# A change to a kernel

A Trainium2 kernel in raw Bass. Each change is traced through the code before it is run; then its result is given, and at the end why.

## The inputs

From the reference program:

~~~python
D_MODEL = 1024
BATCH = 1
SEQ = 1024
DEPTH = 2
CHUNK = 64
HEAD_DIM = 64
A_Q_HEADS = 8
A_KV_HEADS = 2
A_WINDOW = 128
A_WINDOW_CHUNKS = A_WINDOW // CHUNK
B_HEADS = 8
SB_BLOCK = 128
C_HEADS = 16
C_LEFT_CHUNKS = 8
C_REL_CLIP = 256
C_REL_SIZE = (CHUNK - 1) + C_REL_CLIP + 1
T5_BUCKETS = 32
T5_MAX_DIST = 128
N_GROUPS = 4
EXPERTS_PER_GROUP = 8
N_EXPERTS = N_GROUPS * EXPERTS_PER_GROUP
D_EXPERT = 512
MOE_TOP_K = 2
MOE_BLOCK = 128
DEEPNORM_ALPHA = (2 * DEPTH) ** 0.25
DEEPNORM_BETA = (8 * DEPTH) ** -0.25
LN_EPS = 1e-5
NEG_INF = -1e30
N_EVEN = (DEPTH + 1) // 2
N_ODD = DEPTH // 2
A_Q_W = A_Q_HEADS * HEAD_DIM
A_KV_W = A_KV_HEADS * HEAD_DIM
B_W = B_HEADS * HEAD_DIM
AB_SPLIT_SIZES = (A_Q_W, A_KV_W, A_KV_W, B_W, B_W, B_W)
AB_IN = sum(AB_SPLIT_SIZES)
AB_OUT = A_Q_W + B_W
C_W = C_HEADS * HEAD_DIM
kernel_name = "hybrid_swa_stickbreak_chunkattn_hmoe"
_drawn_inputs = setup_inputs
def setup_inputs(seed: int = 0) -> dict:
    key = jax.random.key(seed)
    ks = jax.random.split(key, 18)
    f32 = jnp.float32
    nrm = lambda k, shape, sc: jax.random.normal(k, shape, f32) * sc
    return {
        "x": nrm(ks[0], (BATCH, SEQ, D_MODEL), 1.0),
        "ab_w_in": nrm(ks[1], (N_EVEN, D_MODEL, AB_IN), D_MODEL ** -0.5),
        "ab_w_out": nrm(ks[2], (N_EVEN, AB_OUT, D_MODEL), AB_OUT ** -0.5 * DEEPNORM_BETA),
        "ab_sinks": nrm(ks[3], (N_EVEN, A_Q_HEADS), 0.5),
        "t5_bias": nrm(ks[4], (T5_BUCKETS, A_Q_HEADS), 0.5),
        "c_w_in": nrm(ks[5], (N_ODD, D_MODEL, 3 * C_W), D_MODEL ** -0.5),
        "c_w_out": nrm(ks[6], (N_ODD, C_W, D_MODEL), C_W ** -0.5 * DEEPNORM_BETA),
        "c_rel_bias": nrm(ks[7], (N_ODD, C_HEADS, C_REL_SIZE), 0.5),
        "ln_gain": 1.0 + nrm(ks[8], (DEPTH, 2, D_MODEL), 0.02),
        "ln_bias": nrm(ks[9], (DEPTH, 2, D_MODEL), 0.02),
        "moe_w_group": nrm(ks[10], (DEPTH, D_MODEL, N_GROUPS), D_MODEL ** -0.5),
        "moe_b_group": nrm(ks[11], (DEPTH, N_GROUPS), 0.01),
        "moe_w_router": nrm(ks[12], (DEPTH, N_GROUPS, D_MODEL, EXPERTS_PER_GROUP), D_MODEL ** -0.5),
        "moe_b_router": nrm(ks[13], (DEPTH, N_GROUPS, EXPERTS_PER_GROUP), 0.01),
        "moe_w_gate": nrm(ks[14], (DEPTH, N_EXPERTS, D_MODEL, D_EXPERT), D_MODEL ** -0.5),
        "moe_w_up": nrm(ks[15], (DEPTH, N_EXPERTS, D_MODEL, D_EXPERT), D_MODEL ** -0.5),
        "moe_w_down": nrm(ks[16], (DEPTH, N_EXPERTS, D_EXPERT, D_MODEL), D_EXPERT ** -0.5 * DEEPNORM_BETA),
    }
def setup_inputs(seed=0):
    import zlib
    import numpy as np
    out = dict(_drawn_inputs(seed))
    spreads = {}
    factors = {'ab_sinks': 25.416,
     'c_rel_bias': 2.957,
     'moe_b_group': 17.033,
     'moe_b_router': 7.258,
     't5_bias': 2.956}
    for name, (base, spread) in spreads.items():
        noise = np.random.default_rng([zlib.crc32(name.encode()), seed]).standard_normal(out[name].shape)
        drawn = base * np.exp(spread * noise) if base else spread * noise
        out[name] = jnp.asarray(drawn.astype(out[name].dtype))
    for name, factor in factors.items():
        out[name] = (out[name] * factor).astype(out[name].dtype)
    return out
~~~

## The kernel

This version passes the check below. Parts that the changes do not touch are left out, as marked.

~~~python
import math
from contextlib import ExitStack
import numpy as np
import concourse.bass as bass
import concourse.mybir as mybir
F32 = mybir.dt.float32
F32R = mybir.dt.float32r
BF16 = mybir.dt.bfloat16
I32 = mybir.dt.int32
ALU = mybir.AluOpType
ACT = mybir.ActivationFunctionType
AX = mybir.AxisListType
P = 128
SEQ = 1024
D = 1024
TILES = SEQ // P
CH = D // P
DH = 64
BANK = 512
CHUNK = 64
ALPHA = 4 ** 0.25
LN_EPS = 1e-5
NEG = -1e30
# ... lines 24 to 32 left out
SLOT_W = 4096
KB = 256
AT_X_HI, AT_X_LO, AT_ROWS, AT_WORK = 0, 32, 64, 96
# ... lines 36 to 51 left out
        self.kv, self.kv_from, self.spread = kv, kv_from, spread
# ... lines 53 to 58 left out
        self.m, self.pair = m, pair
# ... lines 60 to 65 left out
class Layer:
    def __init__(self, pairs, first, fills):
        self.pairs = pairs
        self.steps = TILES * len(pairs)
        self.jobs = [Job(m, pairs[n]) for m, n in first]
# ... lines 71 to 79 left out
        halves += [(i, g) for i in range(self.first, len(self.jobs)) for g in range(2)]
        self.nth = {half: n for n, half in enumerate(halves)}
        self.nth_split = {}
        for i, g in halves:
            if self.jobs[i].m != V:
# ... lines 85 to 87 left out
        for i, j in enumerate(self.jobs):
            so_far[self.slot[i]] += 16 * len(j.cols)
            self.landed.append(so_far[self.slot[i]])
        self.pieces = []
        for pair, jobs in zip(pairs, self.fills):
            todo = [(i, g, part) for i in jobs for g in range(2) for part in range(2)]
# ... lines 94 to 99 left out
        for s in range(self.steps):
            pair, t = self.at(s)
            own = {"low": count}
            if t == 0 and (V, pair.n) in self.index:
                own["values"] = count + 1
            if pair.blocks[t] > 4:
                own["high"] = count + 1
            count += len(own)
            self.group.append(own)
    def at(self, s):
        return self.pairs[s // TILES], s % TILES
    def groups_to(self, s):
        return max(self.group[s].values()) + 1
    def needed(self, n):
        return max(self.nth[self.index[Q, n], 1], self.nth[self.index[K, self.pairs[n].kv_from], 1]) + 1
    def before(self, n):
        same = [o.n for o in self.pairs[:n] if o.kv == self.pairs[n].kv]
# ... lines 117 to 137 left out
class Chain:
    def __init__(self, eng, sem, base=0):
        self.eng, self.sem, self.base, self.n = eng, sem, base, 0
    def link(self, ins):
        self.n += 1
        ins.then_inc(self.sem, 1)
        self.eng.wait_ge(self.sem, self.base + self.n)
def build(nc, x, ab_w_in, ab_w_out, ab_sinks, t5_bias, c_w_in, c_w_out, c_rel_bias, ln_gain, ln_bias,
          moe_w_group, moe_b_group, moe_w_router, moe_b_router, moe_w_gate, moe_w_up, moe_w_down, out):
    ctx = ExitStack()
    with ctx:
        def sb(name, shape, dt=F32):
            return ctx.enter_context(nc.sbuf_tensor(name, shape, dt))
        x1_dram = nc.dram_tensor("x1_rows", [SEQ, D], F32).ap()
        x2_dram = nc.dram_tensor("x2_rows", [SEQ, D], F32).ap()
# ... lines 153 to 160 left out
        psum = ctx.enter_context(nc.psum_tensor("psum", [P, 8 * BANK], F32))
        def bank(b, n=1):
            return psum[:, b * BANK:(b + n) * BANK]
# ... lines 164 to 168 left out
        plan = sb("plan", [P, EXTRA + 2], I32)
# ... lines 170 to 180 left out
        def place(kb, elements, dt=F32):
            names[0] += 1
            assert kb * 1024 + elements * (2 if dt == BF16 else 4) <= ARENA_KB * 1024
            return nc.alloc_sbuf_tensor_at(f"arena_{names[0]}", [P, elements], dt, offset=arena0 + int(kb * 1024))[:]
        class Pen:
            def __init__(self, kb):
                self.kb = kb
            def __call__(self, elements, dt=F32):
                a = place(self.kb, elements, dt)
                self.kb += (elements + 7) // 8 * 8 / KB
                return a
        x_hi = place(AT_X_HI, CH * SEQ, F32R).rearrange("p (c t) -> p c t", c=CH)
        x_lo = place(AT_X_LO, CH * SEQ, F32R).rearrange("p (c t) -> p c t", c=CH)
        rows_all = place(AT_ROWS, TILES * D).rearrange("p (t d) -> p t d", t=TILES)
        line_c = place(AT_WORK + 52, LINE_C)
        line_a = place(AT_WORK + 56, LINE_A)
# ... lines 197 to 201 left out
        def lasting_sems(*names):
            return [ctx.enter_context(nc.semaphore(n)) for n in names]
# ... lines 204 to 215 left out
        w_raw = [place(AT_WORK + 4 * m, CH * P) for m in range(3)]
# ... lines 217 to 221 left out
        def fetch_job(eng, layer, i):
            slot = LAYERS[layer].slot[i]
            for c0, w, at in LAYERS[layer].jobs[i].cols:
                eng.dma_start(raw_of(layer, i).rearrange("p (c n) -> p c n", c=CH)[:, :, at:at + w],
                             w_in_of[layer].rearrange("(p c) n -> p c n", c=CH)[:, :, c0:c0 + w]
                             ).then_inc(raw_in[slot], 16)
        first_w_hi = [place(AT_WORK + 89 + 8 * i, CH * P, F32R) for i in range(2)]
        first_w_lo = [place(AT_WORK + 93 + 8 * i, CH * P, F32R) for i in range(2)]
        first_raw = [place(kb, CH * P) for kb in (AT_WORK + 93, AT_WORK + 101, 8)]
        def raw_of(layer, i):
            return first_raw[i] if layer == 1 and i < 3 else w_raw[LAYERS[layer].slot[i]]
        y_chunks = [place(AT_ROWS + 4 * n, SEQ) for n in range(CH)]
        def y_of(layer, n):
            return w_raw[0] if layer == 0 and n == CH - 1 else y_chunks[n]
        out_slots = [place(AT_WORK + 89 + 4 * i, D) for i in range(4)] + w_raw[1:3]
# ... lines 237 to 239 left out
        def fetch_out(sp, layer, c):
            if layer == 0 and c < 4:
                for h in range(2):
                    r0 = c * DH + 256 * h
                    sp.dma_start(out_slots[c][DH * h:DH * (h + 1), :], w_out_of[0][r0:r0 + DH, :]
# ... lines 245 to 251 left out
        def split_hi(act, tile, src):
            return act.copy(tile, src)
        def split_lo(eng, tile, src, high):
            return eng.tensor_tensor(tile, src, high.bitcast(F32), ALU.subtract)
# ... lines 256 to 262 left out
        class Load:
            def __init__(self):
# ... lines 265 to 269 left out
                tab_in, line_ready, ident_ready, turned, hi_kept, lo_kept, sink_in = sems(
                    "tab_in", "line_ready", "ident_ready", "turned", "hi_kept", "lo_kept", "sink_in")
                self.sink_in = sink_in
                self.early = 0
# ... lines 274 to 306 left out
                def scalar(act, split_w, keep_half, first_split):
                    def keep_tile(t):
                        for g in (2 * t, 2 * t + 1):
                            act.wait_ge(turned, g + 1)
                            split_hi(act, cols_of(x_hi, g % 2, g // 2), by_chunk(g % 4)).then_inc(hi_kept, 1)
# ... lines 312 to 330 left out
                def vector(dve, split_w, keep_half):
                    def keep_tile(t):
                        for g in (2 * t, 2 * t + 1):
                            dve.wait_ge(hi_kept, g + 1)
                            split_lo(dve, cols_of(x_lo, g % 2, g // 2), by_chunk(g % 4),
# ... lines 336 to 375 left out
                    turn_tile(6)
                    first_halves(2)
                    turn_tile(7)
                    pe.wait_ge(lo_kept, 2 * TILES)
                self.half_ready = lambda pe: pe.wait_ge(lo_kept, TILES)
                self.sync, self.gpsimd, self.scalar, self.vector, self.tensor = sync, gpsimd, scalar, vector, tensor
        def attention(layer, lead):
            plan = LAYERS[layer]
            n_a = sum(pair.kind == "a" for pair in plan.pairs)
            n_soft = sum(pair.soft for pair in plan.pairs)
            has_b = n_soft < len(plan.pairs)
# ... lines 387 to 403 stand in the diff
                probs_t = [[pen(SEQ) for _ in range(2)] for _ in range(2)]
                left.append([pen(SEQ), place(AT_ROWS + 28, SEQ)])
                floor = place(WK + 8, SEQ)
                assert pen.kb <= WK + 89
                pen = Pen(WK + 60)
                biased = [pen(width + 8) for _ in range(2)]
                probs_a = [[pen(width + 8) for _ in range(2)] for _ in range(2)]
                assert pen.kb <= WK + 68
                pen = Pen(WK + 84.25)
                bias = [[pen(width) for _ in range(2)] for _ in range(2)]
                assert pen.kb <= WK + 89
            else:
# ... lines 416 to 419 left out
                assert pen.kb <= WK + 89
# ... lines 421 to 425 left out
            (hi_ready, lo_ready, proj_done, hi_kept, proj_kept, o_ready, y_kept, bias_ready, dve_seq, pool_seq,
             consts_ready, s_ready0, s_ready1, s_read0, s_read1, low_ready0, low_ready1, e_ready0, e_ready1,
             p_ready0, p_ready1, t_ready0, t_ready1, t_copied0, t_copied1, bias_in0,
             bias_in1) = sems(*[f"{s}_{layer}" for s in (
                 "hi_ready", "lo_ready", "proj_done", "hi_kept", "proj_kept", "o_ready", "y_kept", "bias_ready",
# ... lines 431 to 436 left out
            t_ready, t_copied = (t_ready0, t_ready1), (t_copied0, t_copied1)
            bias_in = (bias_in0, bias_in1)
            B_TURN, B_PROJ, B_OUT = 4, 6, 7
            def need(eng, sem, n):
                if n > 0:
                    eng.wait_ge(sem, n)
            def probs_of(s, h):
                pair, t = plan.at(s)
                if pair.soft:
                    return probs_a[s % 2][h][:, ahead:]
# ... lines 447 to 452 stand in the diff
                start = 2 * h * BANK + (0 if nk <= BANK else BANK - first)
                return start, [(a, first) for a in range(0, nk, first)]
            def score_cols(pair, t, h):
                start, _ = score_pieces(pair, t, h)
                return psum[:, start:start + pair.blocks[t] * P]
            def high(pair, t):
                return pair.blocks[t] > 4
            def job_bank(i, g):
                return bank(6 + plan.nth[i, g] % 2 if i < plan.first else B_PROJ)
            def half_cols(g):
                return slice(g * BANK, (g + 1) * BANK)
            block = open_block()
            @block.sync
            def _(sp):
                def fetch_bias(n):
                    pair = plan.pairs[n]
# ... lines 469 to 477 left out
                lead.sync(sp)
                fetch_bias(0)
                for n in range(len(plan.pairs)):
                    for at, i in enumerate(plan.fills[n]):
                        need(sp, lo_ready, (i if plan.slot[i - 1] == plan.slot[i] else 1) - lead.early)
                        fetch_job(sp, layer, i)
                        if at == 0 and n + 1 < n_soft:
                            fetch_bias(n + 1)
                sp.wait_ge(proj_done, 2 * len(plan.jobs))
# ... lines 487 to 489 left out
            def _(pe):
                def project(i, g, part):
                    steps = ((w_hi[w_slot(i)], x_hi), (w_hi[w_slot(i)], x_lo), (w_lo[w_slot(i)], x_hi))
                    for a in range(12 * part, 12 * part + 12):
                        k, c = a // CH, a % CH
                        if a == 0:
                            n = plan.nth[i, g]
                            need(pe, proj_kept, n - (1 if n <= 2 * plan.first else 0))
                            need(pe, hi_ready, i + 1 - lead.early)
                            if i == 0 and g == 0:
                                lead.half_ready(pe)
                        if k == 2 and c == 0:
                            need(pe, lo_ready, i + 1 - lead.early)
                        w, xs = steps[k]
                        mm = pe.matmul(job_bank(i, g), w[:, c * P:(c + 1) * P], xs[:, c, half_cols(g)],
                                       start=(a == 0), stop=(a == 23))
                    if part == 1:
                        mm.then_inc(proj_done, 1)
                def scores(s):
                    pair, t = plan.at(s)
                    if t == 0:
                        pe.wait_ge(proj_kept, plan.needed(pair.n))
                    for h in range(2):
                        need(pe, s_read[h], s)
                    b, kv, k0 = pair.n % 2, pair.kv, pair.key0(t)
# ... lines 515 to 526 stand in the diff
                    pair, t = plan.at(s)
                    g = 0 if what == "low" else 1
                    if what == "low":
                        pe.wait_ge(p_ready[h], s + 1)
                    need(pe, t_copied[h], plan.group[s][what])
                    for b in range(4 * g, min(pair.blocks[t], 4 * g + 4)):
                        mm = pe.transpose(bank(B_TURN + h)[:, (b - 4 * g) * P:(b - 4 * g + 1) * P],
                                          probs_of(s, h)[:, b * P:(b + 1) * P], ident[:])
                    mm.then_inc(t_ready[h], 1)
                def turn_values(s, h):
                    pair, _ = plan.at(s)
                    pe.wait_ge(proj_kept, 2 * plan.index[V, pair.n] + 2)
# ... lines 539 to 543 left out
                def apply(s):
                    pair, t = plan.at(s)
# ... lines 546 to 550 left out
                    for b in range(pair.blocks[t]):
                        for h in range(2):
                            mm = pe.matmul(bank(B_OUT)[DH * h:DH * (h + 1), (t % 4) * P:(t % 4 + 1) * P],
                                           v_r[pair.kv][:, (kt + b) * P + DH * h:(kt + b) * P + DH * (h + 1)],
# ... lines 555 to 557 left out
                lead.tensor(pe, project)
# ... lines 559 to 562 left out
                for s in range(plan.steps):
                    pair, t = plan.at(s)
# ... lines 565 to 585 left out
            def keep_turned(eng, copy, s, h, what):
                pair, t = plan.at(s)
# ... lines 588 to 590 left out
                copy(probs_t[s % 2][h][:, a:b], bank(B_TURN + h)[:, 0:b - a]).then_inc(t_copied[h], 1)
            def free_for(eng, i):
                job = plan.jobs[i]
                n = job.pair.n
                if job.m == Q:
                    for h in range(2):
                        need(eng, s_ready[h], TILES * (n - 1))
                elif job.m == K and plan.before(n) is not None:
# ... lines 599 to 601 left out
            def _(act):
                def split_w(i):
                    act.wait_ge(raw_in[plan.slot[i]], raw_before[layer][plan.slot[i]] + plan.landed[i])
                    if i >= plan.first:
                        act.wait_ge(proj_done, plan.nth[i - 2, 1] + 1)
                    act.copy(w_hi[w_slot(i)], raw_of(layer, i)).then_inc(hi_ready, 1)
                def keep_half(i, g):
                    job = plan.jobs[i]
                    b, kv = job.pair.n % 2, job.pair.kv
                    cols = half_cols(g)
                    if job.m != V:
# ... lines 613 to 621 stand in the diff
                    pair, _ = plan.at(s)
                    act.wait_ge(t_ready[h], plan.group[s]["values"] + 1)
                    if plan.before(pair.n) is not None:
                        act.wait_ge(o_ready, TILES * (plan.before(pair.n) + 1))
                    act.copy(v_r[pair.kv][:, half_cols(h)], bank(B_TURN + h)).then_inc(t_copied[h], 1)
                def soft(s, h):
                    pair, t = plan.at(s)
                    nk = pair.blocks[t] * P
                    act.wait_ge(low_ready[h] if pair.kind == "a" else s_read[h], s + 1)
                    if s >= 2:
# ... lines 632 to 635 left out
                def sigmoid(s, h):
                    pair, t = plan.at(s)
# ... lines 638 to 644 left out
                def begin(s):
                    for h in range(2):
                        if plan.at(s)[0].soft:
# ... lines 648 to 650 left out
                lead.scalar(act, split_w, keep_half, lambda: act.wait_ge(lo_ready, 3 - lead.early))
# ... lines 652 to 656 left out
                for s in range(plan.steps):
                    pair, t = plan.at(s)
# ... lines 659 to 662 left out
                    for h in range(2):
                        keep_turned(act, act.copy, s, h, "low")
# ... lines 665 to 667 left out
                    if high(pair, t) and not pair.soft:
                        for h in range(2):
                            keep_turned(act, act.copy, s, h, "high")
# ... lines 671 to 673 left out
            def _(dve):
                chain = Chain(dve, dve_seq)
                def split_w(i):
                    dve.wait_ge(hi_ready, i + 1 - lead.early)
                    split_lo(dve, w_lo[w_slot(i)], raw_of(layer, i), w_hi[w_slot(i)]).then_inc(lo_ready, 1)
                def keep_half(i, g):
                    job = plan.jobs[i]
                    b, kv = job.pair.n % 2, job.pair.kv
                    cols = half_cols(g)
                    if job.m == V:
                        dve.wait_ge(proj_done, plan.nth[i, g] + 1)
# ... lines 685 to 695 stand in the diff
                            for h in range(2):
                                dve.wait_ge(t_ready[h], plan.group[TILES * max(old)]["values"] + 1)
                        if job.pair.soft:
                            dve.tensor_copy(v_t[:, cols], job_bank(i, g)).then_inc(proj_kept, 1)
                        else:
                            value_steps(job.pair, job_bank(i, g), g)
                    if g == 1 and i != plan.first - 1 and plan.first <= i + 2 < len(plan.jobs):
                        split_w(i + 2)
                def value_steps(pair, values, g):
                    a, b = g * BANK, (g + 1) * BANK
                    if g == 0:
# ... lines 707 to 710 left out
                    dve.tensor_tensor(v_t[:, a:b], v_t[:, a:b], values, ALU.subtract).then_inc(proj_kept, 1)
                def lower(s, h):
                    pair, t = plan.at(s)
# ... lines 714 to 729 left out
                def scale(s):
                    pair, t = plan.at(s)
                    for h in range(2):
                        dve.wait_ge(e_ready[h], s + 1)
                        ins = dve.reciprocal(recip[s % 2][h], rowsum[s % 2][h])
                    chain.link(ins)
# ... lines 736 to 738 left out
                def product(s, h):
                    pair, t = plan.at(s)
# ... lines 741 to 748 left out
                    dve.tensor_tensor_scan(left[s % 2][h][:, SEQ - nk:SEQ][:, ::-1], keep[h][:, 0:nk][:, ::-1],
                                           floor[:, SEQ - nk:SEQ][:, ::-1], 1.0, ALU.mult, ALU.max
                                           ).then_inc(p_ready[h], 1)
                def keep_y(s):
                    pair, t = plan.at(s)
# ... lines 754 to 757 left out
                    else:
                        for i in range(4):
                            a = t - 3 + i
                            ins = dve.tensor_scalar(y[:, a * P:(a + 1) * P], bank(B_OUT)[:, i * P:(i + 1) * P],
                                                    last_values[b_of(pair)][:, a:a + 1], None, ALU.add)
                        ins.then_inc(y_kept, 1)
                def begin(s):
                    for h in range(2):
                        if plan.at(s)[0].soft:
# ... lines 767 to 769 left out
                lead.vector(dve, split_w, keep_half)
                if n_a:
                    dve.wait_ge(lead.sink_in, 16)
# ... lines 773 to 776 left out
                if plan.at(0)[0].soft:
                    scale(0)
                split_w(plan.first + 1)
                for s in range(plan.steps):
                    pair, t = plan.at(s)
# ... lines 782 to 785 left out
                    if s + 1 < plan.steps and plan.at(s + 1)[0].soft:
# ... lines 787 to 796 left out
            def _(pool):
                lead.gpsimd(pool)
                chain = Chain(pool, pool_seq)
                for n in range(n_soft):
                    pool.wait_ge(bias_in[n % 2], 32 * (n // 2 + 1))
                    first = CHUNK if n_a else 0
                    for h in range(2):
# ... lines 804 to 806 left out
                        ins = pool.memset(bias[n % 2][h][CHUNK:P, width - first - CHUNK:width], NEG)
                    ins.then_inc(bias_ready, 1)
                if has_b:
                    pool.wait_ge(lo_ready, 3)
                    pool.wait_ge(bias_ready, n_soft)
                    chain.link(pool.memset(floor, 0.0))
                    pool.affine_select(out=floor[:, SEQ - P:SEQ], in_=floor[:, SEQ - P:SEQ],
# ... lines 814 to 841 left out
        AT_W_HI, AT_W_LO = AT_WORK + 12, AT_WORK + 44
        class MixerOut:
            def __init__(self, layer, moe):
                self.layer, self.moe = layer, moe
                n = f"_m{layer}"
                w_hi = place(AT_W_HI, CH * D, F32R).rearrange("p (c n) -> p c n", c=CH)
                w_lo = place(AT_W_LO, CH * D, F32R).rearrange("p (c n) -> p c n", c=CH)
                x_t = place(AT_WORK, D)
                gain_bias = place(AT_WORK + 4, 2 * D).rearrange("p (k n) -> p k n", k=2)
# ... lines 851 to 863 left out
                T, G, E = TILES, GROUPS, EXPERTS
# ... lines 865 to 883 left out
                one = place(AT_CHOICE, ENTRIES * E, BF16).rearrange("p (f e) -> p f e", f=ENTRIES)
                rank = place(AT_CHOICE + 1, ENTRIES)
                count_row = place(AT_CHOICE + 1.25, E)
# ... lines 887 to 890 left out
                ended = place(44, EXTRA * E).rearrange("p (j e) -> p j e", j=EXTRA)
# ... lines 892 to 899 left out
                def sync(sp):
# ... lines 901 to 913 left out
                    for cols, src in ((gain_cols, ln_gain), (bias_cols, ln_bias)):
                        sp.dma_start(cols, src[layer, 0:1, :].rearrange("o (p c) -> (o p) c", c=CH)
# ... lines 916 to 923 left out
                    for k, src in enumerate((ln_gain, ln_bias)):
# ... lines 925 to 939 left out
                def tensor(pe):
# ... lines 941 to 959 left out
                    def ranks(g):
# ... lines 961 to 963 left out
                        for i, t in enumerate(ROUTE_GROUPS[g]):
                            cols = rank_bank(g)[:, i * E:(i + 1) * E]
                            mm = pe.matmul(cols, before_bf[:], chosen[:, t, :], start=True, stop=(t == 0))
                            if t > 0:
                                mm = pe.matmul(cols, ones_bf[:], so_far[:, t, :], start=False, stop=True)
# ... lines 969 to 976 left out
                    def product(t, half, c, k, **more):
                        ys, w = ((x_hi, w_hi), (x_lo, w_hi), (x_hi, w_lo))[k]
# ... lines 979 to 1050 left out
                def scalar(act, split_gate):
                    for c in range(CH):
                        split_hi(act, x_hi[:, c, :], y_of(layer, c)).then_inc(yh_kept, 1)
                        act.wait_ge(out_in[c], out_landed[layer][c])
                        split_hi(act, w_hi[:, c, :], out_slots[c]).then_inc(wh_ready, 1)
                    def keep_turned(t):
                        if t >= 1:
                            act.wait_ge(log_ready, t + 1)
                        for half in range(2):
                            act.wait_ge(x_turned, 2 * t + half + 1)
                            act.copy(x_t[:, half * BANK:(half + 1) * BANK], bank(B_TURN + half)).then_inc(x_kept, 1)
# ... lines 1062 to 1074 left out
                def vector(dve):
                    chain = Chain(dve, chain_sem)
                    L = chain.link
                    for c in range(CH):
                        dve.wait_ge(yh_kept, c + 1)
                        split_lo(dve, x_lo[:, c, :], y_of(layer, c), x_hi[:, c, :]).then_inc(yl_kept, 1)
                        dve.wait_ge(wh_ready, c + 1)
                        split_lo(dve, w_lo[:, c, :], out_slots[c], w_hi[:, c, :]).then_inc(wl_ready, 1)
# ... lines 1083 to 1125 left out
                    def choose(g, parts=(0, 1)):
# ... lines 1127 to 1144 left out
                        if 0 in parts:
# ... lines 1146 to 1152 left out
                            for i in range(nt):
                                ins = dve.tensor_tensor(se[:, i, :].rearrange("p (g e) -> p g e", g=G),
# ... lines 1155 to 1172 left out
                        ins = dve.tensor_tensor(chosen[:, ts, :], ones[0], ones[1], ALU.add)
                        for t in group[:-1]:
                            L(ins)
                            ins = dve.tensor_tensor(so_far[:, t + 1, :], so_far[:, t, :], chosen[:, t, :], ALU.add)
                        ins.then_inc(chosen_sent, 1)
                        dve.wait_ge(chosen_sent, g + 1)
                        t = group[-1]
                        ins = dve.tensor_tensor(so_far[:, t + 1, :], so_far[:, t, :], chosen[:, t, :], ALU.add)
                        if g == len(ROUTE_GROUPS) - 1:
                            ins.then_inc(chosen_sent, 1)
# ... lines 1183 to 1242 left out
                    dve.tensor_tensor(gap, m2, m1, ALU.subtract).then_inc(sent, 1)
# ... lines 1244 to 1316 left out
        class Moe:
            def __init__(self, layer):
# ... lines 1319 to 1326 left out
                self.sems = [nc.alloc_semaphore(s + self.n) for s in names]
# ... lines 1328 to 1337 left out
            def half_of(self, e, w, s):
                cols = slice(s * SLOT_W // 2, (s + 1) * SLOT_W // 2)
                return cols, self.src[w][bass.ds(e, 1), :, cols].rearrange("o p n -> (o p) n")
            def fetch_half(self, sp, e, w, s):
                cols, src = self.half_of(e, w, s)
                sp.dma_start(self.raw[w][:, cols], src).then_inc(self.raw_in[w][s], 16)
# ... lines 1344 to 1346 left out
            def run(self, before, combine):
# ... lines 1348 to 1358 left out
                hi_ready, lo_ready, used = (hi0, hi1, hi2), (lo0, lo1, lo2), (gate_done, up_done, down_done)
# ... lines 1360 to 1363 left out
                w_hi, w_lo = self.w_hi, self.w_lo
# ... lines 1365 to 1378 left out
                LAST = EXPERTS - 1
                picks, tail = combine.picks, (combine.tail_hi, combine.tail_lo)
                HALF = SLOT_W // 2
# ... lines 1382 to 1432 left out
                def _(sp):
                    before.sync(sp)
                    sp.wait_ge(lo_ready[GATE], 1 + 2)
                    sp.wait_ge(rows_in[0], 16)
                    self.fetch(sp, 1, GATE)
                    def refill(w, e):
                        for s in range(2):
                            sp.wait_ge(lo_ready[w], 1 + 2 * (e - 1) + s + 1)
# ... lines 1441 to 1450 left out
                    sp.wait_ge(lo_ready[GATE], 1 + 2 * EXPERTS)
                    combine.weights_ahead(sp)
                    sp.wait_ge(lo_ready[UP], 1 + 2 * EXPERTS)
# ... lines 1454 to 1465 left out
                    sp.wait_ge(lo_ready[DOWN], 1 + 2 * EXPERTS)
# ... lines 1467 to 1474 left out
                    def more(j):
# ... lines 1476 to 1478 left out
                        for w in range(3):
                            for s in range(2):
                                cols, src = self.half_of(e, w, s)
                                sp.dma_start(self.x_raw[w][:, cols], src).then_inc(x_raw, 16)
# ... lines 1483 to 1490 left out
                def _(pool):
                    def gather(b, token, sem):
                        pool.indirect_dma_start(out=rows[b], out_offset=None, in_=x1_dram,
                                                in_offset=bass.IndirectOffsetOnAxis(ap=token, axis=0),
                                                bounds_check=SEQ - 1, oob_is_err=False).then_inc(sem, 16)
# ... lines 1496 to 1513 left out
                    def clear_rows():
                        for b in range(2):
                            ins = pool.memset(rows[b], 0.0)
                        ins.then_inc(rows_ready, 1)
# ... lines 1518 to 1565 left out
                def _(pe):
# ... lines 1567 to 1570 left out
                    def gate(e, b, mid=None):
# ... lines 1572 to 1574 left out
                        def wait_lo():
                            if mid:
                                mid()
                            pe.wait_ge(lo_ready[GATE], 1 + 2 * (e + 1))
# ... lines 1579 to 1587 left out
                    def step(e, i, b, last):
# ... lines 1589 to 1593 left out
                        mm_in(pe, UP, b, B_UP, up_hi,
                              lambda: pe.wait_ge(lo_ready[UP], 1 + 2 * (e + 1))).then_inc(up_done, 1)
# ... lines 1596 to 1608 left out
                        mm_down(pe, down_hi, lambda: pe.wait_ge(lo_ready[DOWN], 1 + 2 * (e + 1)),
# ... lines 1610 to 1636 left out
                def _(act):
                    def split_half(w, e, s):
                        act.wait_ge(self.raw_in[w][s], 1 + 16 * (e + 1))
                        cols = slice(s * HALF, (s + 1) * HALF)
                        act.copy(w_hi[w][:, cols], self.raw[w][:, cols]).then_inc(hi_ready[w], 1)
# ... lines 1642 to 1651 left out
                    act.copy(c_hi[0], bank(B_XT, 2)).then_inc(xh_kept, 1)
                    act.wait_ge(xt_ready, 1 + 2)
                    act.copy(c_hi[1], bank(B_XT, 2)).then_inc(xh_kept, 1)
                    split(GATE, 1)
                    def step(e, i, b, last):
# ... lines 1657 to 1663 left out
                        if e > 0 and not last:
                            act.wait_ge(up_done, 1 + e)
                            act.wait_ge(xt_ready, 1 + e + 2)
                            act.copy(c_hi[1 - b], bank(B_XT, 2)).then_inc(xh_kept, 1)
# ... lines 1668 to 1673 left out
                        act.copy(h_hi, bank(B_HT)).then_inc(hh_kept, 1)
# ... lines 1675 to 1677 left out
                        if not last:
                            act.wait_ge(down_done, 1 + e + 1)
                            act.copy(res[b][:, 0:BANK], bank(B_Y)).then_inc(y_act, 1)
                            return
                        act.wait_ge(lo_ready[GATE], 1 + 2 * EXPERTS)
# ... lines 1683 to 1687 left out
                        for s in range(2):
                            act.wait_ge(down_done, ALL_DOWN - 1 + s)
                            act.mul(tail[0][:, s * BANK:(s + 1) * BANK], bank(B_Y + s), w_slot).then_inc(tail_hi, 1)
# ... lines 1691 to 1694 left out
                    def more(j):
                        for w in range(3):
# ... lines 1697 to 1699 left out
                            act.copy(w_hi[w], self.x_raw[w]).then_inc(x_hi_w, 1)
                        act.wait_ge(x_turn, 1 + j + 1)
                        act.copy(c_hi[0], bank(B_XT, 2)).then_inc(x_colh, 1)
# ... lines 1703 to 1705 left out
                        act.copy(h_hi, bank(B_HT)).then_inc(x_hth, 1)
# ... lines 1707 to 1717 left out
                def _(dve):
                    def split_half(w, e, s):
                        cols = slice(s * HALF, (s + 1) * HALF)
                        dve.wait_ge(hi_ready[w], 1 + 2 * e + s + 1)
                        split_lo(dve, w_lo[w][:, cols], self.raw[w][:, cols], w_hi[w][:, cols]
                                 ).then_inc(lo_ready[w], 1)
# ... lines 1724 to 1726 left out
                    def keep_cols(e, b):
                        dve.wait_ge(xh_kept, 1 + e + 1)
                        split_lo(dve, c_lo[b], bank(B_XT, 2), c_hi[b]).then_inc(xl_kept, 1)
# ... lines 1730 to 1738 left out
                    def step(e, i, b, last):
# ... lines 1740 to 1751 left out
                        split_lo(dve, h_lo, bank(B_HT), h_hi).then_inc(hl_kept, 1)
# ... lines 1753 to 1780 left out
                        for s in range(2):
                            cols = slice(s * BANK, (s + 1) * BANK)
                            dve.wait_ge(tail_hi, s + 1)
                            dve.scalar_tensor_tensor(out=tail[1][:, cols], in0=bank(B_Y + s), scalar=w_slot,
                                                     in1=tail[0][:, cols].bitcast(F32), op0=ALU.mult,
                                                     op1=ALU.subtract).then_inc(tail_lo, 1)
                        if not combine.last:
                            combine.make(dve, 0)
                    def place_weights():
                        pairs = slot_rows[:, LAST, 1:2]
# ... lines 1791 to 1805 left out
                    def more(j):
                        for w in range(3):
                            dve.wait_ge(x_hi_w, 1 + 3 * j + w + 1)
                            ins = split_lo(dve, w_lo[w], self.x_raw[w], w_hi[w])
                        ins.then_inc(x_w, 1)
                        dve.wait_ge(x_colh, 1 + j + 1)
                        split_lo(dve, c_lo[0], bank(B_XT, 2), c_hi[0]).then_inc(x_cols, 1)
# ... lines 1813 to 1815 left out
                        split_lo(dve, h_lo, bank(B_HT), h_hi).then_inc(x_htl, 1)
# ... lines 1817 to 1827 left out
        class Combine:
# ... lines 1829 to 1866 left out
            def split_early_hi(self, act, i):
                if not self.last:
                    act.wait_ge(raw_in[i], raw_before[1][i] + LAYERS[1].landed[i])
                    split_hi(act, first_w_hi[i], first_raw[i]).then_inc(early_hi, 1)
# ... lines 1871 to 1876 left out
            def scale_rows(self, act, t):
                self.rows_here(act, t)
                if t not in self.by_vector:
                    ins = self.scale(act, self.firsts, 0, t)
                if t >= MADE:
                    ins = self.scale(act, self.seconds, 1, t)
                ins.then_inc(scaled, 1)
# ... lines 1884 to 1907 left out
            def begin(self):
# ... lines 1909 to 1911 left out
                (summed, added, var_ready, root_ready, scale_ready, normed, gained, shifted, ended, turned,
                 hi_kept, lo_kept, out_done, chain_sem) = sems(*[s + n for s in (
# ... lines 1914 to 1940 left out
                def sum_up(pe, t):
# ... lines 1942 to 1948 left out
                    for s in range(2):
                        cols = slice(s * BANK, (s + 1) * BANK)
                        into = sum_banks(t)[:, cols]
# ... lines 1952 to 1962 left out
                def add(dve, chain, t):
# ... lines 1964 to 1969 left out
                    if t < MADE:
                        self.was_made(dve, t)
                        ins = dve.tensor_tensor(held(t), firsts[t], sum_banks(t), ALU.add)
                    else:
                        self.x1_here(dve, t)
                        ins = dve.scalar_tensor_tensor(out=held(t), in0=x1[t], scalar=ALPHA, in1=sum_banks(t),
                                                       op0=ALU.mult, op1=ALU.add)
                    ins.then_inc(added, 1)
# ... lines 1978 to 1992 left out
                def scalar(act, split_w=None, keep_half=None, first_split=None):
                    def keep_tile(t):
# ... lines 1995 to 1997 left out
                        for g in (2 * t, 2 * t + 1):
                            act.wait_ge(turned, g + 1)
                            split_hi(act, cols_of(x_hi, g % 2, g // 2), by_chunk(g % 2)).then_inc(hi_kept, 1)
# ... lines 2001 to 2018 left out
                def vector(dve, split_w=None, keep_half=None):
                    chain = Chain(dve, chain_sem)
                    def keep_tile(t):
                        for g in (2 * t, 2 * t + 1):
                            dve.wait_ge(hi_kept, g + 1)
# ... lines 2024 to 2100 left out
        lead = Load
        for layer in range(2):
# ... lines 2103 to 2105 left out
            lead = combine.begin
# ... lines 2107 to 2122 left out
~~~

## The check

Each version is built for the chip and then run in the instruction-level simulator with its race detector on. The run must end, and the outputs must be finite and agree with the reference within bounds. A version can fail by a data race, a semaphore race, a deadlock, NaN or inf, wrong values, a read of memory that it has not written, or a refusal by the build. The simulator fills memory that was never written with NaN and refuses most reads of bytes that still belong to an earlier tile. The race detector takes semaphore waits and drains, with what follows from them, as order. Queue order serves between TensorE's matmuls and transposes, except in the row-tile case below; on another engine it does not order a compute instruction's write after an earlier compute instruction's read, whatever the distance. It also counts as data races, when nothing orders them, two engines on one PSUM bank and 32-partition quadrant, reads included; two matmuls from different row tiles of one tiling mode into one bank and quadrant; and two Pool instructions in which different Q7 cores both read or both write the same 16 partitions, the cores being counted from each operand's start partition. A wait on an engine's compute instruction covers its earlier compute instructions. Most reads of SBUF or PSUM bytes last written under another tensor's name are refused, padding included.

## Change 1, to the kernel above

~~~diff
--- before.py
+++ after.py
@@ -387,17 +387,21 @@
             soft_steps = n_soft * TILES
             width, ahead = (256, 1) if n_a else (640, 0)
             WK = AT_WORK
-            w_hi = first_w_hi + [place(WK + 32, CH * P, F32R)]
+            w_hi = first_w_hi + [place(WK + 36, CH * P, F32R)]
             w_lo = first_w_lo + [place(WK + 40, CH * P, F32R)]
             def w_slot(i):
                 return i if i < plan.first else i % 2
             pen = Pen(WK + 12)
-            q_hi, q_lo = [pen(SEQ, F32R) for _ in range(2)], [pen(SEQ, F32R) for _ in range(2)]
-            k_hi, k_lo = [pen(SEQ, F32R) for _ in range(2)], [pen(SEQ, F32R) for _ in range(2)]
+            q_two, k_two = [[[pen(SEQ, F32R) for _ in range(2)] for _ in range(2)] for _ in range(2)]
             v_r = [pen(SEQ) for _ in range(2)]
             assert pen.kb == WK + 52
             small = place(WK + 105, 64)
             v_t = place(WK + 4, SEQ)
+            q_homes = [place(AT_ROWS + 4 * n, SEQ, F32R) for n in range(8)]
+            if layer == 0:
+                q_homes[7] = place(WK, SEQ, F32R)
+            else:
+                q_homes[0] = place(WK + 8, SEQ, F32R)
             if has_b:
                 keep = [pen(SEQ) for _ in range(2)]
                 left = [[pen(SEQ) for _ in range(2)]]
@@ -447,6 +451,12 @@
                 return left[s % 2][h][:, SEQ - pair.blocks[t] * P:]
             def b_of(pair):
                 return pair.n % 2
+            def own(h):
+                return slice(DH * h, DH * (h + 1))
+            def other(h):
+                return own(1 - h)
+            def q_hi(n):
+                return q_homes[n]
             def score_pieces(pair, t, h):
                 nk = pair.blocks[t] * P
                 first = nk if nk <= BANK else nk // 2
@@ -515,12 +525,15 @@
                     places = [score_pieces(pair, t, h) for h in range(2)]
                     done = [None, None]
                     for a, w in places[0][1]:
-                        for k, (qs, ks) in enumerate(((q_hi, k_hi), (q_lo, k_hi), (q_hi, k_lo))):
-                            for h in range(2):
-                                own = slice(DH * h, DH * (h + 1))
-                                at = places[h][0] + a
-                                done[h] = pe.matmul(psum[:, at:at + w], qs[b][own, t * P:(t + 1) * P],
-                                                    ks[kv][own, k0 + a:k0 + a + w], start=(k == 0), stop=(k == 2))
+                        keys = slice(k0 + a, k0 + a + w)
+                        into = [psum[:, places[h][0] + a:places[h][0] + a + w] for h in range(2)]
+                        qs = slice(t * P, (t + 1) * P)
+                        for h in range(2):
+                            pe.matmul(into[h], q_hi(pair.n)[own(h), qs], k_two[kv][h][own(h), keys],
+                                      start=True, stop=False)
+                        for h in range(2):
+                            done[h] = pe.matmul(into[h], q_two[b][h][:, qs], k_two[kv][h][:, keys],
+                                                start=False, stop=True)
                     for h in range(2):
                         done[h].then_inc(s_ready[h], 1)
                 def turn(s, h, what):
@@ -613,9 +626,16 @@
                         act.wait_ge(proj_done, plan.nth[i, g] + 1)
                         free_for(act, i)
                     if job.m == Q:
-                        act.mul(q_hi[b][:, cols], job_bank(i, g), DH ** -0.5).then_inc(hi_kept, 1)
+                        if layer == 0 and job.pair.n == len(plan.pairs) - 1:
+                            act.wait_ge(lo_ready, len(plan.jobs) - lead.early)
+                        act.mul(q_hi(job.pair.n)[:, cols], job_bank(i, g), DH ** -0.5)
+                        for h in range(2):
+                            ins = act.mul(q_two[b][h][other(h), cols], job_bank(i, g)[own(h), :], DH ** -0.5)
+                        ins.then_inc(hi_kept, 1)
                     elif job.m == K:
-                        act.copy(k_hi[kv][:, cols], job_bank(i, g)).then_inc(hi_kept, 1)
+                        for h in range(2):
+                            ins = act.copy(k_two[kv][h][own(h), cols], job_bank(i, g)[own(h), :])
+                        ins.then_inc(hi_kept, 1)
                     if g == 1 and i != plan.first - 1 and plan.first <= i + 2 < len(plan.jobs):
                         split_w(i + 2)
                 def keep_values(s, h):
@@ -685,11 +705,17 @@
                     else:
                         dve.wait_ge(hi_kept, plan.nth_split[i, g] + 1)
                     if job.m == Q:
-                        dve.scalar_tensor_tensor(out=q_lo[b][:, cols], in0=job_bank(i, g), scalar=DH ** -0.5,
-                                                 in1=q_hi[b][:, cols].bitcast(F32), op0=ALU.mult, op1=ALU.subtract
-                                                 ).then_inc(proj_kept, 1)
+                        for h in range(2):
+                            ins = dve.scalar_tensor_tensor(out=q_two[b][h][own(h), cols], in0=job_bank(i, g)[own(h), :],
+                                                           scalar=DH ** -0.5,
+                                                           in1=q_hi(job.pair.n)[own(h), cols].bitcast(F32),
+                                                           op0=ALU.mult, op1=ALU.subtract)
+                        ins.then_inc(proj_kept, 1)
                     elif job.m == K:
-                        split_lo(dve, k_lo[kv][:, cols], job_bank(i, g), k_hi[kv][:, cols]).then_inc(proj_kept, 1)
+                        for h in range(2):
+                            ins = split_lo(dve, k_two[kv][h][other(h), cols], job_bank(i, g)[own(h), :],
+                                           k_two[kv][h][own(h), cols])
+                        ins.then_inc(proj_kept, 1)
                     else:
                         old = [n for m, n in plan.index if m == V and n < job.pair.n]
                         if old:
~~~

### Trace

1. Hunks in order.
 - Placement: `w_hi[2]` moves from `WK + 32` to `WK + 36`. `q_hi/q_lo/k_hi/k_lo` become `q_two[b][h]` and `k_two[kv][h]`. `q_homes[n]` is new, at `AT_ROWS + 4 * n`, with `q_homes[7]` at `WK` in layer 0 and `q_homes[0]` at `WK + 8` in layer 1.
 - Helpers: `own`, `other` and `q_hi(n)`.
 - Scores: three K=64 passes become one K=64 pass plus one K=128 pass, in PSUM banks 0 to 3.
 - ACT `keep_half`: Q gets three writes and, for the last pair of layer 0, a wait on `lo_ready`. K gets two half-partition copies.
 - DVE `keep_half`: Q and K low parts are written per head.

2. Space. The pen starts at WK+12, and each 1024-element fp32 buffer takes 4 KiB. `q_two` sits at 12, 16, 20, 24; `k_two` at 28, 32, 36, 40; `v_r` at 44, 48. Ten buffers end at 52, so `assert pen.kb == WK + 52` holds.

3. Arithmetic. For head 0, `q_two[b][0]` holds q_lo in partitions 0-63 and q_hi of head 0 in 64-127. `k_two[kv][0]` holds k_hi in 0-63 and k_lo in 64-127. The K=128 product is q_lo·k_hi + q_hi·k_lo, and the K=64 pass adds q_hi·k_hi. Head 1 mirrors this. These are the same three terms, all scaled by `DH ** -0.5` on the Q side, so values are kept.

4. Are all 128 partitions written before PE reads? For Q, ACT writes `other(h)` and DVE writes `own(h)`. For K, ACT writes `own(h)` and DVE `other(h)`, both for each h and column half. `hi_kept` rises on ACT's last write and DVE waits on it. `proj_kept` rises on DVE's last write, and `scores` waits `plan.needed(pair.n)`. The names written and read agree.

5. Operand legality. Starts are partitions 0 and 64, and each `own(h)` or `other(h)` access spans 64 partitions. An output may start in another quadrant than its input; the Vector page's held model treats that as a start delay. Each DVE instruction has one PSUM input and one SBUF input, so it has neither two PSUM inputs nor two SBUF inputs in different quadrants.

6. PSUM order in the scores. At nk=128 head 0 uses bank 0 and head 1 bank 2. At nk=640, first=320: pieces lie at columns 192-511 of bank 0 and 0-319 of bank 1, with head 1 two banks higher. At nk=1024 each piece fills a bank. So every `start=True` clears a bank holding no open group. Could row tiles collide? The K=64 tiles at rows 0 and 64 write different banks. In head 1's bank a row-64 tile is followed by a full 128-row matmul. The Trainium skill's PSUM page puts the collision on different row tiles of one tiling mode; a full-array matmul is not another 64-row tile of that mode, and matmuls complete in program order. No conflict follows.

7. The moved `w_hi[2]`. Old positions 32 and 40 aliased `k_hi[1]` and `k_lo[1]`. New positions 36 and 40 alias `k_two[1][0]` and `k_two[1][1]`, again only kv=1. The first writer for kv=1 comes after a later job's `proj_done`, and that PE instruction follows job 2's matmuls, which themselves waited for DVE's `lo_ready`. Left at 32, it would have hit `k_two[0][1]`, written by K of pair 0. What the leads keep at WK+36 and WK+16 is in lines left out.

8. Reuse of `q_two` and `k_two`. `free_for` waits `s_ready[h]` at `TILES * (n - 1)`: for n=2 that is 8, all of pair 0's scores; for n=7 it is 48, through pair 5. This covers the same `b`. DVE follows through `hi_kept`. The K branch keeps its call to `free_for`, whose body is partly left out.

9. `q_homes` against y. `y_of(0, n)` lies at the same bytes for n=0..6, and pair 7 uses `w_raw[0]` for both. `keep_y` at t=3 writes columns 0-511 and at t=7 columns 512-1023. Its input depends on scores t=0..3 or 4..7 of that pair. Scores read only `t * P:(t + 1) * P`, so a run-ahead score t=4 reads columns 512-639, untouched by the first write. Each y write therefore follows the reads of the columns it covers.

10. `q_homes` against other holders. In layer 0, `left[1][1]` at AT_ROWS+28 is why Q of pair 7 moves. Row tiles 0 to 3 are transposed before `half_ready`, so Q of pair 0 in tile 0 follows those PE reads. In layer 1, `q_homes[0]` at WK+8 avoids the row tiles while the lead uses them. Later Q jobs are fetched after `lead.sync(sp)`; whether that waits for the lead's row stores is left out. `out_slots[5]` shares WK+8, but its reload is after `proj_done` reaches `2 * len(plan.jobs)` as far as shown, and the last PE instruction counted there follows pair 0's scores.

11. `q_homes[7]` at `w_raw[0]`. Could a weight fetch still use it? The added `act.wait_ge(lo_ready, len(plan.jobs) - lead.early)`, with `early` 0 in `Load`, waits until every raw weight has been split by DVE. DVE had waited `hi_ready`, so ACT's own earlier reads are covered too. The data race closes on that line.

12. Can the wait deadlock? ACT issues `split_w(i + 2)` at the end of `keep_half(i, 1)`. With N jobs, the last split is issued in `keep_half(N - 3, 1)`. If the last Q job is N-2 or N-1, the split is already issued on ACT and DVE, and the fetch needs only `lo_ready` N-1, so the wait ends. If it is N-3, its half 0 would wait for a split that its half 1 issues, and the kernel would hang. The order of jobs comes from `fills`, in lines left out. `turn_values` waits `2 * index[V] + 2`, which suits V closing the first three jobs, but says nothing about Q against K at the end.

13. Weighing. Arithmetic, coverage and bank use close in printed lines; slot reuse and y overlap close there only in part. The riskiest new access is the Q write into `w_raw[0]`; the `lo_ready` wait closes it as a race, and its one danger is a hang if that job stands third from last. No printed line shows that, so the forecast is a pass, with deadlock the main alternative and an overlap with a lead's buffer behind it.

Verdict before the run: it passes the check (chance of passing: 60 in 100).

### Result

The version passed the check. It also gave the right result on a Trainium2 chip.

## Why change 1 passed

A near version failed with a data race:

~~~text
RaceCondition: Single-core race (core 0)
WRITE(arena_31_79) without proper synchronization with prior op WRITE(arena_38_86) which is Activation instruction #18, but this WRITE is only synchronized with Activation instructions through #13.
Prior Instruction I-3045 : ACT TensorCopy out=[dt.float32r@arena_38_86_set+65536:[[1024, 64], [1, 512]]] in=[dt.float32@psum_set+265216:[[4096, 64], [1, 512]]]  update:S[hi_kept_0]++1
Current Instruction I-3051 : ACT TensorCopy wait:S[raw_2]>=16 out=[dt.float32r@arena_31_79_set:[[1024, 128], [1, 1024]]] in=[dt.float32@arena_8_56_set:[[1024, 128], [1, 1024]]]  update:S[hi_ready_0]++1
~~~

From that version to this one:

~~~diff
--- before.py
+++ after.py
@@ -388,5 +388,5 @@
             width, ahead = (256, 1) if n_a else (640, 0)
             WK = AT_WORK
-            w_hi = first_w_hi + [place(WK + 32, CH * P, F32R)]
+            w_hi = first_w_hi + [place(WK + 36, CH * P, F32R)]
             w_lo = first_w_lo + [place(WK + 40, CH * P, F32R)]
             def w_slot(i):
~~~

The most fragile spot is the third projection weight tile, which shares bytes with the new key buffers. From `pen = Pen(WK + 12)`, `q_two` takes WK+12 to WK+24, then `k_two[0]` has WK+28 and WK+32, and `k_two[1]` has WK+36 and WK+40. `place(WK + 36, CH * P, F32R)` therefore overlays `k_two[1][0]`, and `w_lo[2]` at WK+40 overlays `k_two[1][1]`. Both belong to kv=1. A later K job writes them only after its `proj_done` wait, and its matmuls follow job 2's on PE.

The near version kept WK+32, which is `k_two[0][1]`. Counting `place` calls from `w_hi[2]` as arena_31, that buffer is arena_38, as in the message. I-3045 is the head-1 K copy: partitions 64 on, columns 0-511. I-3051, waiting on raw_2, is `split_w(2)` overwriting the whole tile. For job 2 the `proj_done` wait is skipped, since it applies only to `i >= plan.first`, so the raw wait is the only one that `split_w(2)` itself makes before the second ACT write.

The deciding rule, from the message, is that a second ACT write needs synchronization with the first. Ordering alone would likely still destroy pair 0's keys; not run. Before the change WK+32 was `k_hi[1]`, also kv=1, and that protected it.

The trace in hindsight. Step 7 decided it: it placed the tile on `k_two[1][0]` and named `k_two[0][1]`, "written by K of pair 0", as the danger of the old address. The near run confirms that pair. Step 5 is loose on one point: the held model compares an instruction's start quadrants with those of earlier Vector instructions, not its output with its own input; its conclusion is unaffected.

Steps 7, 8, 10 and 12 left parts open on unprinted lines: the leads' buffers, the rest of `free_for`, the row stores and the order of jobs. The pass settles, for this build, that the added `lo_ready` wait in step 12 does not hang and that the detector finds no overlap with a lead's buffers; the chip run agrees in result. Step 10 did not weigh `q_homes[0]` against any later layer 1 `fetch_job` into `w_raw[2]` at WK+8; the slots are left out.

To carry over. When a change regroups buffers inside a fixed region, recompute which of them every hand-placed alias now covers, even if the total size is unchanged, and check that the new partner's first write comes after the alias's last use, or the alias's first write after the partner's last use.
